# A change to a kernel

A Trainium2 kernel in raw Bass. Each change is traced through the code before it is run; then its result is given, and at the end why.

## The inputs

From the reference program:

~~~python
D_MODEL = 1024
BATCH = 1
SEQ = 512
DEPTH = 2
N_MIXERS = 2
HEAD_DIM = 64
N_HEADS = D_MODEL // HEAD_DIM
ATTN_WIDTH = N_HEADS * HEAD_DIM
ROPE_THETA = 10000.0
NORM_EPS = 1e-6
NSA_KV_HEADS = 2
NSA_GROUP = N_HEADS // NSA_KV_HEADS
NSA_KV_WIDTH = NSA_KV_HEADS * HEAD_DIM
NSA_BRANCHES = 3
CMP_LEN = 32
CMP_STRIDE = 16
CMP_HIDDEN = 256
SLC_LEN = 64
SLC_TOP = 16
WIN_LEN = 512
NSA_IN = ATTN_WIDTH + 6 * NSA_KV_WIDTH + ATTN_WIDTH + NSA_BRANCHES * N_HEADS
SLC_Q_BLOCK = 32
WIN_Q_BLOCK = 128
DIL_PATTERNS = ((128, 1), (512, 4), (2048, 16))
DIL_GROUP_HEADS = (N_HEADS - 2 * (N_HEADS // 3), N_HEADS // 3, N_HEADS // 3)
DIL_IN = 4 * ATTN_WIDTH
DIL_Q_BLOCK = 32
DEPTH_2 = 1
N_Q_HEADS = 8
N_KV_HEADS = 2
Q_PER_KV = N_Q_HEADS // N_KV_HEADS
ATTN_WIDTH_2 = N_Q_HEADS * HEAD_DIM
KV_WIDTH = N_KV_HEADS * HEAD_DIM
WINDOW = 128
ATTN_BLOCK = WINDOW
CONV_WIDTH = D_MODEL - ATTN_WIDTH_2
CONV_K = 3
IN_PROJ_WIDTH = ATTN_WIDTH_2 + 2 * KV_WIDTH + 3 * CONV_WIDTH
def setup_inputs(seed=0):
    out = dict(first_inputs(seed))
    for name, value in second_inputs(seed + 1).items():
        if name != "x":
            out[name + "_2"] = value
    return out
def setup_inputs(seed=0):
    import zlib
    import numpy as np
    out = dict(_drawn_inputs(seed))
    spreads = {}
    factors = {'norm_g': 5.637,
     'ada_b': 4.553,
     'nsa_pe_k': 8.0,
     'nsa_pe_v': 8.0,
     'nsa_ck_w1': 4.466,
     'nsa_ck_w2': 4.407,
     'norm1_g_2': 7.341,
     'q_norm_g_2': 8.0,
     'k_norm_g_2': 8.0,
     'sinks_2': 8.0,
     'attn_out_g_2': 8.0,
     'conv_out_g_2': 8.0,
     'norm2_g_2': 8.0,
     'peer_wq_2': 3.939,
     'peer_subkeys_2': 3.993,
     'peer_u_2': 4.387,
     'peer_v_2': 3.937}
    for name, (base, spread) in spreads.items():
        noise = np.random.default_rng([zlib.crc32(name.encode()), seed]).standard_normal(out[name].shape)
        drawn = base * np.exp(spread * noise) if base else spread * noise
        out[name] = jnp.asarray(drawn.astype(out[name].dtype))
    for name, factor in factors.items():
        out[name] = (out[name] * factor).astype(out[name].dtype)
    return out
~~~

## The kernel

This version passes the check below. Parts that the changes do not touch are left out, as marked.

~~~python
import math
from contextlib import ExitStack
import numpy as np
import concourse.bass as bass
from concourse import mybir
F32 = mybir.dt.float32
F32R = mybir.dt.float32r
U32 = mybir.dt.uint32
I32 = mybir.dt.int32
ALU = mybir.AluOpType
ACT = mybir.ActivationFunctionType
AX = mybir.AxisListType
P = 128
T = 512
D = 1024
TT = T // P
KD = D // P
DH = 64
HALF = DH // 2
NH = 16
NQ2, NKV2 = 8, 2
SCALE = DH ** -0.5
EPS = 1e-6
BIG = 1e30
N_CMP, CMP_PAD = 31, 32
CMP_H = 256
SPAN = 16
PH, PK, PTOP = 8, 128, 16
DIL_GROUPS = ((0, 6), (6, 11), (11, 16))
# ... lines 30 to 37 stand in the diff
             band129=2 * P, band128=2 * P, mcmp=TT * CMP_PAD, iota=P, iota16=PTOP,
             valid=TT)
CONST_FIRST = 2 * P
SMALL = dict(c=KD, c2=KD, ng0=KD, ng1=KD, fg=KD, n1g=KD, n2g=KD, adab=96, qg=1, kg=1,
             aog=4, cog=4, convw=12, sinks=NQ2, pek=16, pev=16, w2k=2 * DH, w2v=2 * DH, invf=1)
def offsets(widths):
    at, out = 0, {}
    for name, w in widths.items():
        out[name] = (at, at + w)
        at += w
    return out, at
CONST_AT, CONST_W = offsets(CONST)
SMALL_AT, SMALL_W = offsets(SMALL)
ADA6, ADA9, ADA12 = range(25, 29), (4, 5, 6, 7, 12, 13, 14, 15), (7, 8, 9, 10)
VALUES_TURN = (("cmp_w1", 2), ("vsw", 1), ("cmp_w1", 3), ("vsw", 1), ("cmp_w1", 3), ("vsw", 1))
def stream():
    order = []
    def load(name, count=1):
        order.extend([name] * count)
    load("ada", FIRST_PIECES)
    load("cmp_in", 2)
    load("ksw", 2)
    load("q", 8)
    for name, count in VALUES_TURN:
        load(name, count)
    load("z", 2)
    for _ in range(4):
        load("z")
        load("ada", 2)
    load("z", 2)
    load("ada", 40)
    load("nsa_out", 8)
    def with_modulation(pieces, units):
        for u, name in enumerate(pieces):
# ... lines 72 to 83 left out
PIECES = {name: [n for n, other in enumerate(STREAM) if other == name] for name in dict.fromkeys(STREAM)}
V_COLS = 2 * P + 3 * NH
RAW = ("ada", "cmp_w1", "subkeys")
def build(nc, w_stream, consts_in, small_dram, x_in, pos_in, perm_in, u_in, v_in, u_rows, out, gates_dram, gelu_dram):
    ctx = ExitStack()
    with ctx:
# ... lines 90 to 93 left out
        ps = ctx.enter_context(nc.psum_tensor("ps", [P, 8, 512], F32))
# ... lines 95 to 98 left out
        mod = sb("mod", [P, 96])
        amp = sb("amp", [P, 4, KD])
        csil = sb("csil", [P, 2, KD])
# ... lines 102 to 106 left out
        SLAB = RING_AT + R * PIECE
        sb("slab", [P, SLAB])
        slab_at = nc.sbuf_base - 4 * SLAB
        def place(name, at, shape, dt=F32):
# ... lines 111 to 116 left out
        ring = place("ring", RING_AT, [R, PIECE])
# ... lines 118 to 120 left out
        def S(name):
            a, b = SMALL_AT[name]
            return sml[:, a:b]
# ... lines 124 to 128 left out
                v = v.rearrange("p (a b) -> p a b", b=shape[1])
            elif len(shape) == 3:
                v = v.rearrange("p (a b c) -> p a b c", b=shape[1], c=shape[2])
            return v
        ident = C("ident")
        const_in, const_rest = sem("const_in"), sem("const_rest")
        x_loaded = sem("x_loaded")
        piece_in = [sem(f"piece_in{i}") for i in range(R)]
        piece_used = sem("piece_used")
        dve_step = sem("dve_step")
        counts = {"dve": 0}
        step_sem = {"dve": dve_step}
        def note(who, ins, n=1):
            ins.then_inc(step_sem[who], 1)
            counts[who] += 1
            return counts[who]
        class Work:
            asked = FIRST_PIECES
            used = 0
            hi = 0
            lo = 0
        split_of, n_split = {}, 0
        for n, name in enumerate(STREAM):
            if name not in RAW:
                split_of[n] = n_split
                n_split += 1
        split_list = sorted(split_of)
        raw_used = {}
        hi_done, lo_done = sem("hi_done"), sem("lo_done")
        ada_list = PIECES["ada"]
# ... lines 159 to 165 stand in the diff
        def used_of(n):
            return n - sum(a < n for a in ada_list)
        def ask_pieces(sp, upto):
            while Work.asked < min(upto, N_PIECES):
                n = Work.asked
                m = n - R
                if m >= FIRST_PIECES:
                    if m in split_of:
                        sp.wait_ge(lo_done, split_of[m] + 1)
                    elif m in ada_place:
                        sp.wait_ge(ada_used, ada_place[m] + 1)
                    else:
                        sp.wait_ge(piece_used, used_of(m + 1))
                sp.dma_start(ring[:, n % R, :], w_stream[n]).then_inc(piece_in[n % R], 16)
                Work.asked += 1
        def split_hi(act, n):
# ... lines 182 to 188 stand in the diff
        def split_lo(pool, n):
            i = split_of[n]
            assert i == Work.lo
            Work.lo += 1
            pool.wait_ge(hi_done, i + 1)
            pool.tensor_tensor(w_split[:, i % RS, 1, :], ring[:, n % R, :],
                               w_split[:, i % RS, 0, :].bitcast(F32), ALU.subtract).then_inc(lo_done, 1)
        def piece_ready(pe, n):
            while Work.used in ada_place:
                Work.used += 1
            assert n == Work.used, (n, Work.used)
            Work.used += 1
# ... lines 201 to 207 stand in the diff
            w = piece_ready(pe, n)
            for k in range(KD):
                if src_ready:
                    src_ready.wait(pe, k + 1)
                for a, b in HI_LO:
                    mm = pe.matmul(ps[:, bank, :], w[:, a, k * P:(k + 1) * P], src[b][:, k, :],
                                   start=(k + a + b == 0), stop=(k == KD - 1 and a == 1))
            mm.then_inc(piece_used, 1)
        def feature_group(pe, pieces, banks, src, src_ready, order=range(KD), between=None):
            w = {}
            half = KD // 2
            def product(at, j):
                for a, b in HI_LO:
                    k = order[at]
                    mm = pe.matmul(ps[:, banks[j], :], w[j][:, a, k * P:(k + 1) * P], src[b][:, k, :],
                                   start=(at + a + b == 0), stop=(at == KD - 1 and a == 1))
                return mm
            for at in range(half):
                src_ready.wait(pe, at + 1)
                for j in range(len(banks)):
                    if at == 0:
                        w[j] = piece_ready(pe, pieces[j])
                    product(at, j)
            if between:
                between(pe)
            for j in range(len(banks)):
                for at in range(half, KD):
                    if j == 0:
                        src_ready.wait(pe, at + 1)
                    mm = product(at, j)
                mm.then_inc(piece_used, 1)
        def token_unit(pe, pieces, bank, cols, chunks, src, tokens, bank_free, between=None):
            for k in range(KD):
                if k % chunks == 0:
                    if between:
                        between(pe, k // chunks)
                    w = piece_ready(pe, pieces[k // chunks])
                at = k % chunks * cols
                for i in range(TT):
                    if k == 0:
                        bank_free(pe, i)
                    for a, b in HI_LO:
                        mm = pe.matmul(ps[:, bank + i, 0:cols], src[b][:, k, tokens(i)], w[:, a, at:at + cols],
                                       start=(k + a + b == 0), stop=(k == KD - 1 and a == 1))
                if k % chunks == chunks - 1 or k == KD - 1:
                    mm.then_inc(piece_used, 1)
        def ada_piece(dve, j, sums):
# ... lines 255 to 274 stand in the diff
                dve.scalar_tensor_tensor(out=total, in0=block, scalar=c, in1=total,
                                         op0=ALU.mult, op1=ALU.add).then_inc(ada_used, 1)
        def ada_chunk(pe, chunk, sums, bank):
            pe.wait_ge(ada_used, (chunk + 1) * KD)
            for b in range(KD):
                col = chunk * KD + b
                mm = pe.matmul(ps[:, bank, col:col + 1], sums[:, chunk % sums.shape[1], b * P:(b + 1) * P],
                               C("ones")[:, 0:1], start=True, stop=True)
            mm.then_inc(ada_taken, 1)
        def ada_take(dve, chunk, bank):
            dve.wait_ge(ada_taken, chunk + 1)
            cols = slice(chunk * KD, (chunk + 1) * KD)
            dve.tensor_tensor(mod[:, cols], ps[:, bank, cols], S("adab")[:, cols], ALU.add)
        h_parts = (h_hi, h_lo)
        def keep_busy(pe, bank, n):
            for _ in range(n):
                pe.matmul(ps[:, bank, 3 * P:4 * P], ident, ident, start=True, stop=True)
        def tile_tokens(i):
            return slice(i * P, (i + 1) * P)
        def class_tokens(r):
            return slice(r, T, TT)
        def phase():
            return nc.Block()
        class Since:
            def __init__(self, sem, base):
                self.sem, self.base = sem, base
            def wait(self, eng, n):
                eng.wait_ge(self.sem, self.base + n)
        shared = {}
        def since(name, n):
            s, base = shared.get(name) or (sem(name), 0)
# ... lines 306 to 380 left out
        class ColumnNorm:
# ... lines 382 to 447 left out
            def dve_chain(self, dve, between=None):
                def cols(t, s):
                    return t[:, s * TT:(s + 1) * TT]
                self.summed.wait(dve, 1)
                n = note("dve", dve.tensor_scalar(cols(var, 0), ps[:, 7, 0:TT], 1.0 / D, EPS, ALU.mult, ALU.add))
                dve.wait_ge(dve_step, n)
                dve.scalar_tensor_tensor(out=cols(var, 0), in0=ps[:, 7, 2 * TT:3 * TT], scalar=1.0 / D, in1=cols(var, 0),
                                         op0=ALU.mult, op1=ALU.add).then_inc(self.varied.sem, 1)
                if self.sets == 2:
                    n = note("dve", dve.tensor_scalar(cols(var, 1), ps[:, 7, TT:2 * TT], 1.0 / D, None, ALU.mult))
                    dve.wait_ge(dve_step, n)
                    n = note("dve", dve.scalar_tensor_tensor(out=cols(var, 1), in0=ps[:, 7, 3 * TT:4 * TT],
                                                             scalar=1.0 / D, in1=cols(var, 1), op0=ALU.mult, op1=ALU.add))
                    dve.wait_ge(dve_step, n)
                if between:
                    between()
                self.rooted.wait(dve, 1)
                column_root(dve, cols(var, 0), cols(sdev, 0), ps[:, 7, 4 * TT:5 * TT], cols(rstd, 0))
                if self.sets == 2:
                    first = ps[:, 7, 5 * TT:6 * TT]
                    n = note("dve", dve.tensor_copy(first, cols(rstd, 0)))
                    dve.wait_ge(dve_step, n)
                    for _ in range(2):
                        n = note("dve", dve.tensor_tensor(cols(var, 1), cols(var, 1), first, ALU.mult))
                        dve.wait_ge(dve_step, n)
                    dve.tensor_scalar(cols(var, 1), cols(var, 1), EPS, None, ALU.add).then_inc(self.varied.sem, 1)
                    self.rooted.wait(dve, 2)
                    column_root(dve, cols(var, 1), cols(sdev, 1), ps[:, 7, 4 * TT:5 * TT], cols(rstd, 1))
                    n = note("dve", dve.tensor_tensor(cols(rstd, 1), cols(rstd, 1), first, ALU.mult))
                    dve.wait_ge(dve_step, n)
                dve.sem_inc(self.inverted.sem, 1)
            def pe_spread(self, pe):
                self.inverted.wait(pe, 1)
                for s in reversed(range(self.sets)):
                    for i in range(TT):
                        mm = pe.matmul(ps[:, self.banks[s], tile_tokens(i)],
                                       rstd[:, s * TT + i:s * TT + i + 1].to_broadcast([P, P]), ident,
                                       start=True, stop=True)
                mm.then_inc(self.spread.sem, 1)
# ... lines 487 to 491 left out
                                                 in1=ps[:, self.banks[-1], :], op0=ALU.mult,
                                                 op1=ALU.mult).then_inc(self.scaled.sem, 1)
                    if k >= 1:
                        self.upper.wait(dve, k)
                        dve.scalar_tensor_tensor(out=h_lo[:, k - 1, :], in0=ntmp[:, k - 1, :],
                                                 scalar=self.shifts[:, k - 1:k], in1=h_hi[:, k - 1, :].bitcast(F32),
                                                 op0=ALU.add, op1=ALU.subtract).then_inc(self.done.sem, 1)
            def dve_gain(self, dve):
                for k in range(KD):
                    dve.scalar_tensor_tensor(out=xT[:, k, :], in0=xT[:, k, :], scalar=self.gains[:, k:k + 1],
                                             in1=ps[:, self.banks[0], :], op0=ALU.mult,
                                             op1=ALU.mult).then_inc(self.gained.sem, 1)
            def act_upper(self, act):
                for k in range(KD):
                    self.scaled.wait(act, k + 1)
                    act.activation(h_hi[:, k, :], ntmp[:, k, :], ACT.Identity,
                                   bias=self.shifts[:, k:k + 1]).then_inc(self.upper.sem, 1)
        nsq, ntmp = area(0, KD, T), area(KD * T, KD, T)
        n0 = ColumnNorm(0, amp[:, 0, :], mod[:, 0:8], (5,), stored=True)
        small_in = sem("small_in")
        silu_done = sem("silu_done")
        mod0_done = sem("mod0_done")
        TWO_PI = (6.28125, 0.0019350051879882812, 3.019916050561733e-07)
        ada_sum0 = area(14336, 2, PIECE)
        units2 = [*PIECES["cmp_in"], *PIECES["ksw"], *PIECES["q"], *PIECES["vsw"], *PIECES["z"]]
        with phase() as block:
            @block.sync
            def _(sp):
                sp.dma_start(sml[:, :], small_dram).then_inc(small_in, 16)
                for k in range(0, KD, 4):
# ... lines 522 to 528 stand in the diff
            def _(act):
                act.wait_ge(small_in, 16)
                for i, name in enumerate(("c", "c2")):
                    act.activation(csil[:, i, :], S(name), ACT.Silu).then_inc(silu_done, 1)
                act.wait_ge(x_loaded, 32)
                n0.act_squares_stored(act)
                n0.act_root(act)
                split_hi(act, units2[0])
                split_hi(act, units2[1])
            @block.gpsimd
            def _(pool):
                pool.wait_ge(ada_used, 2 * KD)
                split_lo(pool, units2[0])
                split_lo(pool, units2[1])
# ... lines 543 to 556 stand in the diff
                dve.wait_ge(small_in, 16)
                dve.wait_ge(silu_done, 2)
# ... lines 559 to 573 stand in the diff
        def rope_parts(tag, n, raw, t1, t2, dst, cos, sin, bank0, raw_ready):
            rotated, cosed = since("rope_rotated", n), since("rope_cosed", n)
            sined, roped = since("rope_sined", n), since("rope_roped", n)
            def pe_part(pe, r):
                raw_ready(pe, r)
                if r >= 2:
                    sined.wait(pe, r - 1)
                pe.matmul(ps[:, bank0 + r % 2, :], C("rot"), raw(r), start=True, stop=True).then_inc(rotated.sem, 1)
            def pool_part(pool, r):
                raw_ready(pool, r)
                if r >= 2:
                    roped.wait(pool, r - 1)
                pool.tensor_tensor(t1[:, r % 2, :], raw(r), cos, ALU.mult).then_inc(cosed.sem, 1)
            def dve_part(dve, r):
                rotated.wait(dve, r + 1)
                if r >= 2:
                    roped.wait(dve, r - 1)
                dve.tensor_tensor(t2[:, r % 2, :], ps[:, bank0 + r % 2, :], sin, ALU.mult).then_inc(sined.sem, 1)
                cosed.wait(dve, r + 1)
                sined.wait(dve, r + 1)
                dve.tensor_tensor(dst(r), t1[:, r % 2, :], t2[:, r % 2, :], ALU.add).then_inc(roped.sem, 1)
            return pe_part, pool_part, dve_part, roped, sined
        class Halved:
            def __init__(self, done, whole):
                self.done, self.whole = done, whole
            def wait(self, eng, r):
                self.done.wait(eng, r + max(0, r - self.whole))
        def rope_direct(n, raw, t1, dst, bank, raw_ready, order=lambda r, x: x, halved=0):
            cosed, sined = since("rope_cosed", n), since("rope_sined", 4 * n)
            roped = Halved(since("rope_roped", n + halved), n - halved)
# ... lines 604 to 629 left out
        def evacuated(order, sems):
            def wait(eng, i):
                sems[order[i]].wait(eng, sum(o == order[i] for o in order[:i + 1]))
# ... lines 633 to 649 left out
        ev2 = {who: since("evacuated_" + who, order2.count(who)) for who in ("dve", "act")}
        left2 = evacuated(order2, ev2)
        h1_sum, h1_done, cmp_sum, cmp_zero = sem("h1_sum"), sem("h1_done"), sem("cmp_sum"), sem("cmp_zero")
        rope_nsa = rope_direct(10, lambda r: rp[:, r, :], rt1, lambda r: qr[:, r, :], lambda r: (r + 2) % 4,
                               lambda eng, r: left2(eng, r + 2))
# ... lines 655 to 678 left out
        with phase() as block:
            @block.sync
            def _(sp):
                ask_pieces(sp, PIECES["z"][-1] + 1 + R)
            @block.tensor
            def _(pe):
# ... lines 685 to 689 left out
                feature_group(pe, units2[0:2], (0, 1), h_parts, n0.done)
# ... lines 691 to 706 left out
                def taps_between(pe, piece):
                    taps(pe, (range(0, 2), range(2, 5), range(5, 8))[piece])
# ... lines 709 to 714 left out
                for g in range(2):
                    for ch in range(2):
                        pe.matmul(ps[g * DH:(g + 1) * DH, 6, 128:128 + N_CMP], S("w2k")[:, ch * DH:(ch + 1) * DH],
                                  h1[:, 0, ch, g * N_CMP:(g + 1) * N_CMP], start=(ch == 0), stop=(ch == 1))
                    for ch in range(2):
                        mm = pe.matmul(ps[0:N_CMP, 7, 128 + g * DH:128 + (g + 1) * DH],
                                       h1[:, 1, ch, g * N_CMP:(g + 1) * N_CMP],
                                       S("w2v")[:, ch * DH:(ch + 1) * DH], start=(ch == 0), stop=(ch == 1))
# ... lines 723 to 751 left out
                for u in range(15, 23):
# ... lines 753 to 756 left out
                    if u == 22:
                        pe.wait_ge(c_sub, TT)
                        ada_chunk(pe, 2, ada_sum2, 0)
# ... lines 760 to 773 left out
            def _(act):
# ... lines 775 to 788 left out
                n0.act_upper(act)
# ... lines 790 to 842 left out
            def _(pool):
# ... lines 844 to 846 left out
                n0.done.wait(pool, KD)
                pool.wait_ge(const_rest, 16)
                for u, n in enumerate(parted, 2):
# ... lines 850 to 872 left out
            def _(dve):
                n0.dve_scale(dve)
                for kv in range(2):
# ... lines 876 to 883 left out
                    for half, x in ((1, xc_late), (0, xc)):
                        taps = S("pek" if kv == 0 else "pev")[:, 8 * half:8 * half + 8]
# ... lines 886 to 902 left out
                def cmp_terms(i):
# ... lines 904 to 910 left out
                    v = note("dve", dve.tensor_reduce(cmx, terms, AX.X, ALU.max))
# ... lines 912 to 914 left out
                def cmp_finish(i):
# ... lines 916 to 918 left out
                    v = note("dve", dve.tensor_reduce(cden, by_head(pc[:, i % 2, :]), AX.X, ALU.add))
# ... lines 920 to 955 left out
        def attention(tag, block, units, work, finish, finish_pool=None, pe_filler=None, dve_filler=None, ask=0,
# ... lines 957 to 982 left out
            def wait_copied(eng, n):
                turn = int(n % CY == CY - 1)
                copied[turn].wait(eng, (n + 1) // CY if turn else n + 1 - (n + 1) // CY)
            def copy(n, eng):
                nb = len(units[n][3])
                t_done.wait(eng, n + 1)
                if n >= TB:
                    pv_done.wait(eng, n - TB + 1)
                src, dst = ps[:, 3 + n % 2, 0:nb * P], prt[:, n % TB, 0:nb * P]
                if n % CY < CY - 1:
                    eng.activation(dst, src, ACT.Copy).then_inc(copied[0].sem, 1)
                else:
                    eng.tensor_copy(dst, src).then_inc(copied[1].sem, 1)
            @block.sync
            def _(sp):
                ask_pieces(sp, ask)
            @block.tensor
            def _(pe):
                if pe_first:
                    pe_first(pe)
                for n in range(N + LP):
                    if n < N:
# ... lines 1005 to 1014 left out
                        for j, part in enumerate(k):
# ... lines 1016 to 1029 left out
                    if n >= LP:
# ... lines 1031 to 1035 left out
                        for b, v in enumerate(vb):
# ... lines 1037 to 1125 left out
        def nsa_act_filler(act, n, o_read):
# ... lines 1127 to 1130 left out
            elif n in OUT_AT:
                split_hi(act, out_e + OUT_AT.index(n))
        def nsa_pe_ready(pe, n):
            half, branch, i = groups[n // 8]
            if n % 8 == 0 and branch == 0 and (half, i) in turns:
                pe.wait_ge(turn_lo, turns.index((half, i)) + 1)
# ... lines 1137 to 1150 left out
        def nsa_finish_pool(pool, o_read):
# ... lines 1152 to 1154 left out
            for g, (half, branch, i) in enumerate(groups):
# ... lines 1156 to 1171 left out
        for n, b in enumerate(blocks):
# ... lines 1173 to 1179 left out
        def ada_pe_last(pe):
            for chunk in range(3, 5):
                ada_chunk(pe, 3 + chunk, ada_sum, 7)
        def ada_pe(pe, n):
            for chunk in range(3):
                last = (chunk + 1) * KD - 1
                if n == min(next(i for i, a in enumerate(ada_after) if a > last) + 2, len(nsa_units) - 1):
                    ada_chunk(pe, 3 + chunk, ada_sum, 7)
        with phase() as block:
            attention("nsa", block, nsa_units, WORK, nsa_finish, nsa_finish_pool, ada_pe, ada_dve,
                      ada_list[8 * KD - 1] + 1 + R, prob_at=WR_AT + (split_of[out_e] + 2) % RS * 2 * PIECE,
                      act_filler=nsa_act_filler, pe_ready=nsa_pe_ready, pe_last=ada_pe_last)
        def out_projection(tag, block, at, ready, gate_cols, dve_before, pe_before, act_before, norm,
# ... lines 1193 to 1195 left out
            def _(sp):
                ask_pieces(sp, at + KD + R)
# ... lines 1198 to 1246 left out
        with phase() as block:
            def dve5(dve):
# ... lines 1249 to 1257 left out
                dve.tensor_tensor(mod[:, 24:64], ps[:, 7, 24:64], S("adab")[:, 24:64], ALU.add).then_inc(e_mod, 1)
                dve.wait_ge(e_mod, 1)
                dve.scalar_tensor_tensor(out=amp[:, 1, :], in0=mod[:, 32:40], scalar=1.0, in1=S("ng1"),
                                         op0=ALU.add, op1=ALU.mult)
                v = note("dve", dve.scalar_tensor_tensor(out=amp[:, 2, :], in0=mod[:, 56:64], scalar=1.0, in1=S("n1g"),
                                                         op0=ALU.add, op1=ALU.mult))
                dve.wait_ge(dve_step, v)
                dve.tensor_tensor(amp[:, 2, :], amp[:, 2, :], S("fg"), ALU.mult)
            n1 = ColumnNorm(0, amp[:, 1, :], mod[:, 24:32], (6,))
# ... lines 1267 to 1270 left out
            out_projection("e", block, PIECES["nsa_out"][0], Since(e_lo, 0), mod[:, 16:24], dve5,
# ... lines 1272 to 1282 left out
        ev6 = {who: since("evacuated_" + who, order6.count(who)) for who in ("dve", "act")}
# ... lines 1284 to 1306 left out
        with phase() as block:
            @block.sync
            def _(sp):
                sp.dma_start(orders, perm_in).then_inc(orders_in, 16)
                sp.dma_start(pos_i, pos_in.partition_broadcast(P)).then_inc(pos_loaded, 16)
                ask_pieces(sp, units6[Z_FIRST] + 1 + R)
            @block.tensor
            def _(pe):
                keep_busy(pe, 3, 5)
                n1.pe_spread(pe)
                keep_busy(pe, 3, 7)
# ... lines 1318 to 1371 left out
            def _(dve):
                n1.dve_chain(dve)
# ... lines 1374 to 1428 left out
        def dil_dve_filler(dve, n):
            def step(ins):
                dve.wait_ge(dve_step, note("dve", ins))
            if n in DIL_ADA:
                ada_piece(dve, 8 * KD + DIL_ADA.index(n), ada_sum6)
            if n == POSITIONS_AT:
                dve.wait_ge(pos_loaded, 16)
                step(dve.tensor_copy(rope2[:, 0, :], pos_i))
                step(dve.tensor_scalar(ang, rope2[:, 0, :], S("invf"), None, ALU.mult))
# ... lines 1438 to 1442 left out
            if n in REDUCED_AT:
                i = REDUCED_AT[n]
                for j, part in enumerate(TWO_PI):
# ... lines 1446 to 1452 left out
        def dil_pe_last(pe):
            ada_chunk(pe, 8, ada_sum6, 0)
# ... lines 1455 to 1461 left out
        with phase() as block:
            dnmax, dden = attention("dil", block, dil_units, 20480, dil_finish, width=2 * P, CY=2,
                                    prob_at=20480 + 6 * 2 * P, ask=out_f + 1 + R,
# ... lines 1465 to 1490 left out
        with phase() as block:
# ... lines 1492 to 1516 left out
            def dve8(dve):
# ... lines 1518 to 1520 left out
                for g, (a, b) in enumerate(DIL_GROUPS):
                    v = note("dve", dve.tensor_reduce(own_q[:, 0, g, :], nview[:, :, a:b], AX.X, ALU.min))
                dve.wait_ge(dve_step, v)
                for g, (a, b) in enumerate(DIL_GROUPS):
# ... lines 1525 to 1535 left out
                for g, (a, b) in enumerate(DIL_GROUPS):
                    v = note("dve", dve.tensor_reduce(own_q[:, 1, g, :], shared_den[:, :, a:b], AX.X, ALU.add))
# ... lines 1538 to 1553 left out
                for a in range(2):
                    note("dve", dve.tensor_reduce(both[:, 0, a, 1:3, :], picked_t[:, 2 * a:2 * a + 2], AX.X, ALU.add))
                step(dve.tensor_reduce(both[:, 1, :, 0, :], picked_c.rearrange("p q i r -> p q r i"), AX.X, ALU.add))
                step(dve.tensor_reduce(low, both[:, :, 0].rearrange("p l g c -> p l c g"), AX.X, ALU.min))
# ... lines 1558 to 1561 left out
                step(dve.tensor_reduce(total_f, weight.rearrange("p l g c -> p l c g"), AX.X, ALU.add))
# ... lines 1563 to 1583 left out
            def pe8(pe):
# ... lines 1585 to 1597 left out
                keep_busy(pe, 4, 6)
# ... lines 1599 to 1616 left out
            n2 = ColumnNorm(0, amp[:, 2, :], mod[:, 48:56], (5, 4), S("fg"))
            out_projection("f", block, PIECES["dil_out"][0], Since(f_lo, 0), mod[:, 40:48], dve8, pe8, act8, n2,
# ... lines 1619 to 1632 left out
        ev9 = {who: since("evacuated_" + who, order9.count(who)) for who in ("dve", "act")}
# ... lines 1634 to 1640 left out
        rope_two = rope_parts("r9", 5, lambda r: qn9[:, r, :], rt91, rt92, lambda r: qr9[:, r, :],
                              rope2[:, 0, :], rope2[:, 1, :], 4, lambda eng, r: eng.wait_ge(q_norm, r + 1))
# ... lines 1643 to 1645 left out
        with phase() as block:
            @block.sync
            def _(sp):
                ask_pieces(sp, PIECES["cb"][-1] + 1 + R)
            @block.tensor
            def _(pe):
                keep_busy(pe, 3, 10)
                n2.pe_spread(pe)
                keep_busy(pe, 3, 7)
                feature_group(pe, units9[0:3], (0, 1, 2), h_parts, n2.done)
                for u in range(1, 18):
# ... lines 1657 to 1660 left out
                    if u in (12, 17):
                        rope_two[4].wait(pe, 5)
                        ada_chunk(pe, 9 + u // 17, ada_sum9, 5)
# ... lines 1664 to 1733 left out
            def _(dve):
                n2.dve_chain(dve)
                n2.dve_scale(dve)
                dve.tensor_scalar(neg_sink[:, :], S("sinks"), -1.0, None, ALU.mult)
# ... lines 1738 to 1758 left out
                for step9 in range(7):
# ... lines 1760 to 1764 left out
                    dve.scalar_tensor_tensor(out=qn9[:, r, :], in0=raw9[:, r, :],
                                             scalar=S("qg" if r < 4 else "kg"), in1=ps[:, 6 + r % 2, :],
# ... lines 1767 to 1777 left out
                for u in range(4):
                    left9(dve, 10 + u)
                    w = S("convw")
# ... lines 1781 to 1790 left out
                dve.wait_ge(ada_taken, 11)
                dve.tensor_tensor(mod[:, 72:88], ps[:, 5, 72:88], S("adab")[:, 72:88], ALU.add).then_inc(mod_taken, 1)
                dve.wait_ge(mod_taken, 1)
                dve.scalar_tensor_tensor(out=amp[:, 3, :], in0=mod[:, 80:88], scalar=1.0, in1=S("n2g"),
# ... lines 1795 to 1849 left out
        def win_dve_filler(dve, n):
            u = n // 2 - 3
            if n % 2 == 0 and 0 <= u < 4:
                dve.wait_ge(g_spread, 1)
                dve.scalar_tensor_tensor(out=conv_m[:, u, :], in0=conv[:, u, :], scalar=S("cog")[:, u:u + 1],
# ... lines 1855 to 1877 left out
        with phase() as block:
            def act11(act):
# ... lines 1880 to 1882 left out
                for u in range(4):
                    act.wait_ge(g_t, u + 1)
                    act.activation(h_hi[:, u, :], ps[:, u, :], ACT.Identity,
                                   scale=S("aog")[:, u:u + 1]).then_inc(g_hi, 1)
            def dve11(dve):
# ... lines 1888 to 1893 left out
                for u in range(4):
                    dve.wait_ge(g_hi, 4 + u + 1)
                    dve.scalar_tensor_tensor(out=h_lo[:, u, :], in0=ps[:, u, :], scalar=S("aog")[:, u:u + 1],
# ... lines 1897 to 1905 left out
            n3 = ColumnNorm(10240, amp[:, 3, :], mod[:, 72:80], (6,))
            out_projection("g", block, out_g, Since(g_lo, 0), mod[:, 64:72], dve11, None, act11, n3,
# ... lines 1908 to 1912 left out
        ev12 = {who: since("evacuated_" + who, order12.count(who)) for who in ("dve", "act")}
# ... lines 1914 to 1919 left out
        t_landed = [first_in[i] for i in (0, 1, 7)]
        scv = scs.rearrange("p (s q) k -> p s (q k)", q=4)
        with phase() as block:
            @block.sync
            def _(sp):
                ask_pieces(sp, N_PIECES)
                sp.wait_ge(piece_used, used_of(units12[15] + 1))
                for m in range(RAWS):
                    sp.dma_start(t_raw[:, m, :], u_in[m]).then_inc(t_landed[m], 16)
            @block.tensor
            def _(pe):
                keep_busy(pe, 3, 5)
                n3.pe_spread(pe)
                keep_busy(pe, 3, 7)
# ... lines 1934 to 1950 left out
            def out12(eng, who, u):
                if u < 16:
                    eng.wait_ge(piece_used, used_of(units12[u] + 1))
                    dst = qp[:, u, :]
                else:
                    eng.wait_ge(k_sum, u - 15)
                    s, i, q = (u - 16) // 8, (u - 16) // 2 % 4, u % 2
                    dst = scv[:, i * 4 + s * 2 + q, :]
                if who == "act":
                    eng.activation(dst, ps[:, u % 4, :], ACT.Copy).then_inc(ev12["act"].sem, 1)
                else:
                    eng.tensor_copy(dst, ps[:, u % 4, :]).then_inc(ev12["dve"].sem, 1)
# ... lines 1963 to 1977 left out
            def _(dve):
                n3.dve_chain(dve)
# ... lines 1980 to 2017 left out
        row_turn = [row_at[:j].count(row_at[j]) for j in range(SLOTS)]
# ... lines 2019 to 2037 left out
        gel_in, gate_in = [first_in[i] for i in (2, 6)], first_in[3:5]
        vrow_in = [Since(row_in[i], 16 * row_at.count(i)) for i in range(NBV)]
# ... lines 2040 to 2053 left out
        def lowered(eng, m):
            if on_dve(m):
                eng.wait_ge(t_lo_dve, (m - PK) // VB)
            else:
                eng.wait_ge(t_lo, sum(not on_dve(i) for i in range(m + 1)))
        def table_tile(m):
            return u_in[m] if m < PK else v_in[(m - PK) * P:(m - PK + 1) * P, :]
        with phase() as block:
            @block.sync
            def _(sp):
                def load(m):
                    if m >= RAWS:
                        lowered(sp, m - RAWS)
                    sp.dma_start(t_raw[:, m % RAWS, :], table_tile(m)).then_inc(t_landed[m % RAWS], 16)
                def weights_load(b):
                    s = b % 2
                    for i in range(2):
                        sp.wait_ge(e_stored[i], 16 * (VB // 2) * (b + 1))
                    if b >= 2:
                        sp.wait_ge(w_lo, b - 1)
                    sp.dma_start(gelb[:, s, :].rearrange("p (e t) -> p e t", t=NT), gelu_dram[b]).then_inc(gel_in[s], 16)
                    sp.dma_start(gateb[:, s, :].rearrange("p (c n) -> p c n", c=NCH),
                                 gates_dram[:, :, b * VB * CHUNK:(b + 1) * VB * CHUNK].rearrange("c p n -> p c n")
                                 ).then_inc(gate_in[s], 16)
                for m in range(RAWS, PK + RAWS):
                    load(m)
                    if m == PK:
                        for i in range(2):
                            sp.wait_ge(stored[i], 16 * (NCH // 2))
# ... lines 2083 to 2089 left out
                for i in range(KD // 2):
                    sp.wait_ge(x_final, 2 * i + 2)
                    sp.dma_start(out[:, 2 * i:2 * i + 2, :], xT[:, 2 * i:2 * i + 2, :]).then_inc(out_stored, 16)
                sp.wait_ge(out_stored, 16 * (KD // 2))
            @block.tensor
            def _(pe):
# ... lines 2096 to 2138 left out
                ada_chunk(pe, 11, ada_sum12, 2)
# ... lines 2140 to 2275 left out
            def _(dve):
# ... lines 2277 to 2295 left out
                def top16(src, scratch, values, index, n, us):
# ... lines 2297 to 2300 left out
                    for j in range(n):
                        note("dve", dve.max_index(index[:, j, 0:8], values[:, j, 0:8], src[:, j, :]))
# ... lines 2303 to 2309 left out
                    for j in range(n):
                        v = note("dve", dve.max_index(index[:, j, 8:16], values[:, j, 8:16], scratch[:, j, :]))
                        paced(us)
                    dve.wait_ge(dve_step, v)
                def topk(i):
# ... lines 2315 to 2333 left out
                    for j in range(2):
# ... lines 2335 to 2342 left out
                        step(dve.tensor_reduce(sel[:, j, :], prod.rearrange("p h k a -> p (h k) a"), AX.X, ALU.add))
                        paced(3.3)
                    dve.wait_ge(t_gate, i + 1)
                    step(dve.tensor_reduce(gsum, top, AX.X, ALU.add))
                    step(dve.reciprocal(gsum, gsum))
                    gate = g_tok if i == 0 else sel[:, 2, :]
                    gated = dve.tensor_tensor(gate.rearrange("p (h k) -> p h k", k=PTOP), top,
                                              gsum.unsqueeze(2).to_broadcast([P, PH, PTOP]), ALU.mult)
                    if i == 0:
                        step(gated)
                        step(dve.scalar_tensor_tensor(out=sel[:, 2, :], in0=sel[:, 0, :], scalar=float(PK),
                                                      in1=sel[:, 1, :], op0=ALU.mult, op1=ALU.add))
                        dve.tensor_copy(idx, sel[:, 2, :]).then_inc(idx_ready, 1)
                        dve.wait_ge(idx_ready, 1)
                    else:
                        gated.then_inc(t_sel, 1)
                        dve.wait_ge(t_sel, i)
                    paced(1.0)
                def hots(q):
                    t, r = P + q * QT, q % NQ
                    if q == 0:
                        dve.wait_ge(t_read, TT - 1)
                        dve.wait_ge(t_tr, TT - 1)
                    if q >= NQ:
                        dve.wait_ge(g_done, q - NQ + 1)
                    dve.tensor_tensor(hot_b[:, r, :].rearrange("p (t e) -> p t e", e=P),
                                      ps[:, 3, 0:P].unsqueeze(1).to_broadcast([P, QT, P]),
                                      selT[:, 1, t:t + QT].unsqueeze(2).to_broadcast([P, QT, P]),
                                      ALU.is_equal).then_inc(hot, 1)
                    paced(0.68)
                    for s in range(QT):
                        dve.tensor_scalar(hot_a[:, r * QT + s, :], ps[:, 3, 0:P], selT[:, 0, t + s:t + s + 1],
                                          selT[:, 2, t + s:t + s + 1], ALU.is_equal, ALU.mult).then_inc(hot, 1)
                    paced(1.64)
# ... lines 2377 to 2383 stand in the diff
                def weight_lower(b):
                    s = b % 2
                    dve.wait_ge(w_hi, b + 1)
                    dve.tensor_tensor(w_split[:, s, 1, :], gelb[:, s, :], w_split[:, s, 0, :].bitcast(F32),
                                      ALU.subtract).then_inc(w_lo, 1)
                def table_lower(m):
                    dve.wait_ge(t_hi, m + 1)
                    dve.tensor_tensor(t_split[:, m % RAWS, 1, :], t_raw[:, m % RAWS, :],
                                      t_split[:, m % RAWS, 0, :].bitcast(F32), ALU.subtract).then_inc(t_lo_dve, 1)
                def v_add(j):
                    acc = ps[:, 6:8, :].rearrange("p a b -> p (a b)")
                    vrow_in[j % NBV].wait(dve, 16 * (j // NBV + 1))
                    if j == 0:
                        dve.wait_ge(gelus, PK)
                        dve.tensor_scalar(acc, vrows[0], w_tok[:, 0:1], None, ALU.mult).then_inc(v_added, 1)
                    else:
                        dve.wait_ge(v_added, j)
                        dve.scalar_tensor_tensor(out=acc, in0=vrows[j % NBV], scalar=w_tok[:, j:j + 1], in1=acc,
                                                 op0=ALU.mult, op1=ALU.add).then_inc(v_added, 1)
                step(dve.tensor_copy(ps[:, 3, 0:P], C("iota")))
                dve.tensor_tensor(h_sum, h_hi[:, :, 0:P].bitcast(F32), h_lo[:, :, 0:P].bitcast(F32),
                                  ALU.add).then_inc(h_ready, 1)
                ada_take(dve, 11, 2)
                for i in range(TT):
                    topk(i)
                for q in range(QUADS):
                    hots(q)
                while Pace.dots < SLOTS:
                    dot(Pace.dots)
                    Pace.dots += 1
# ... lines 2414 to 2437 left out
                for k in range(KD):
                    dve.wait_ge(y_turned, k + 1)
                    dve.scalar_tensor_tensor(out=xT[:, k, :], in0=ps[:, (6, 0, 2, 4)[k % 4], :],
                                             scalar=mod[:, 88 + k:89 + k], in1=xT[:, k, :],
# ... lines 2442 to 2450 left out
        at = k % chunks * cols
# ... lines 2452 to 2499 left out
def small_arrays(x):
# ... lines 2501 to 2511 left out
    put("adab", columns(np.concatenate([x["ada_b"][0], x["ada_b"][1], x["ada_b_2"][0]])))
# ... lines 2513 to 2525 left out
def weight_stream(x):
# ... lines 2527 to 2544 left out
    for i, name in enumerate(("dq", "dk", "dv", "dz")):
# ... lines 2546 to 2551 left out
    for i, name in enumerate(("cb", "cc", "cu")):
# ... lines 2553 to 2557 left out
def kernel(**inputs):
# ... lines 2559 to 2562 left out
    arrays = {
        "w_stream": weight_stream(x),
# ... lines 2565 to 2582 left out
~~~

## The check

Each version is built for the chip and then run in the instruction-level simulator with its race detector on. The run must end, and the outputs must be finite and agree with the reference within bounds. A version can fail by a data race, a semaphore race, a deadlock, NaN or inf, wrong values, a read of memory that it has not written, or a refusal by the build. The simulator fills memory that was never written with NaN and refuses most reads of bytes that still belong to an earlier tile.

## Change 1, to the kernel above

~~~diff
--- before.py
+++ after.py
@@ -30,8 +30,9 @@
 R = 4
 RS = 3
 FIRST_PIECES = 16
-FIRST_GROUPS = (1, 1, 2, 3, 3, 3, 2, 1)
-BY_PE = 8
+FIRST_GROUPS = (1, 1, 2, 2, 2, 1, 2, 1)
+FIRST_SEM = (0, 1, "r0", "r1", 2, 2, 3, 3, 4, 4, 6, 6, "r2", "r3", 5, 7)
+BY_PE = (8, 10, 12, 15)
 PIECE = KD * P
 CHUNK = 48
 CONST = dict(ident=P, ones=P, rot=P, bones=P, cos=T, sin=T, causal=T, causal16=P,
@@ -159,7 +160,9 @@
         ada_place = {n: i for i, n in enumerate(ada_list)}
         ada_used = sem("ada_used")
         first_in = [sem(f"first_in{i}") for i in range(len(FIRST_GROUPS))]
-        first_of = [i for i, n in enumerate(FIRST_GROUPS) for _ in range(n)]
+        first_sem = [piece_in[int(i[1])] if i in ("r0", "r1", "r2", "r3") else first_in[i] for i in FIRST_SEM]
+        def first_landed(eng, j):
+            eng.wait_ge(first_sem[j], 16 * FIRST_SEM.count(FIRST_SEM[j]))
         first_at = [place(f"first{j}", at, [PIECE])[:, :] for j, at in enumerate(
             [HR_AT + i * PIECE for i in range(8)] + [8192 + i * PIECE for i in range(6)] + [16384, 17408])]
         ada_taken = sem("ada_taken")
@@ -182,7 +185,7 @@
             i = split_of[n]
             assert i == Work.hi
             Work.hi += 1
-            act.wait_ge(piece_in[n % R], 16 * (n // R + 1 - FIRST_PIECES // R))
+            act.wait_ge(piece_in[n % R], 16 * (n // R + 2 - FIRST_PIECES // R))
             if i >= RS:
                 act.wait_ge(piece_used, used_of(split_list[i - RS] + 1))
             act.activation(w_split[:, i % RS, 0, :], ring[:, n % R, :], ACT.Copy).then_inc(hi_done, 1)
@@ -201,7 +204,7 @@
             if n in split_of:
                 pe.wait_ge(lo_done, split_of[n] + 1)
                 return w_split[:, split_of[n] % RS, :, :]
-            pe.wait_ge(piece_in[n % R], 16 * (n // R + 1 - FIRST_PIECES // R))
+            pe.wait_ge(piece_in[n % R], 16 * (n // R + 2 - FIRST_PIECES // R))
             return ring[:, n % R, :]
         HI_LO = ((0, 0), (0, 1), (1, 0))
         def feature_unit(pe, n, bank, src, src_ready=None):
@@ -255,20 +258,20 @@
             piece, chunk, k = ada_list[j], j // KD, j % KD
             which = int(chunk >= 6)
             c = csil[:, which, k:k + 1]
-            if j == BY_PE:
+            if j in BY_PE:
                 dve.wait_ge(ada_used, j)
                 dve.sem_inc(ada_used, 1)
                 return
             if j < FIRST_PIECES:
-                dve.wait_ge(first_in[first_of[j]], 16 * FIRST_GROUPS[first_of[j]])
+                first_landed(dve, j)
                 block = first_at[j]
             else:
-                dve.wait_ge(piece_in[piece % R], 16 * (piece // R + 1 - FIRST_PIECES // R))
+                dve.wait_ge(piece_in[piece % R], 16 * (piece // R + 2 - FIRST_PIECES // R))
                 block = ring[:, piece % R, :]
             total = sums[:, chunk % sums.shape[1], :]
             if k == 0 and chunk >= 2:
                 dve.wait_ge(ada_taken, chunk - 1)
-            if k == 0 or j == BY_PE + 1:
+            if k == 0 or j == BY_PE[0] + 1:
                 dve.tensor_scalar(total, block, c, None, ALU.mult).then_inc(ada_used, 1)
             else:
                 dve.wait_ge(ada_used, j)
@@ -522,7 +525,7 @@
                     sp.dma_start(xT[:, k:k + 4, :], x_in[:, k:k + 4, :]).then_inc(x_loaded, 16)
                 sp.dma_start(cst[:, 0:CONST_FIRST], consts_in[:, 0:CONST_FIRST]).then_inc(const_in, 16)
                 for j in range(FIRST_PIECES):
-                    sp.dma_start(first_at[j], w_stream[ada_list[j]]).then_inc(first_in[first_of[j]], 16)
+                    sp.dma_start(first_at[j], w_stream[ada_list[j]]).then_inc(first_sem[j], 16)
                 ask_pieces(sp, FIRST_PIECES + R)
                 sp.dma_start(cst[:, CONST_FIRST:CONST_W], consts_in[:, CONST_FIRST:CONST_W]).then_inc(const_rest, 16)
             @block.scalar
@@ -543,14 +546,18 @@
             @block.tensor
             def _(pe):
                 pe.wait_ge(const_in, 16)
+                keep_busy(pe, 3, 14)
                 n0.pe_sums_stored(pe)
-                pe.wait_ge(first_in[first_of[BY_PE]], 16 * FIRST_GROUPS[first_of[BY_PE]])
+                ada_chunk(pe, 0, ada_sum0, 4)
                 pe.wait_ge(silu_done, 1)
-                for b in range(KD):
-                    pe.matmul(ps[:, 4, 32 + b:33 + b], first_at[BY_PE][:, b * P:(b + 1) * P],
-                              csil[:, 0, BY_PE - KD:BY_PE - KD + 1], start=True, stop=True)
-                ada_chunk(pe, 0, ada_sum0, 4)
-                n0.pe_spread(pe)
+                for j in BY_PE:
+                    first_landed(pe, j)
+                    for b in range(KD):
+                        at = (2 + BY_PE.index(j)) * KD + b
+                        pe.matmul(ps[:, 6, at:at + 1], first_at[j][:, b * P:(b + 1) * P],
+                                  csil[:, 0, j - KD:j - KD + 1], start=True, stop=True)
+                    if j == 10:
+                        n0.pe_spread(pe)
                 ada_chunk(pe, 1, ada_sum0, 6)
             @block.vector
             def _(dve):
@@ -559,15 +566,16 @@
                 def pieces(js):
                     for j in js:
                         ada_piece(dve, j, ada_sum0)
-                pieces(range(11))
-                n0.dve_chain(dve, lambda: pieces(range(11, 13)))
-                pieces(range(13, FIRST_PIECES))
+                pieces(range(KD))
+                n0.dve_chain(dve, lambda: pieces(range(KD, 10)))
+                pieces(range(10, FIRST_PIECES))
                 dve.wait_ge(ada_taken, 1)
                 dve.tensor_tensor(mod[:, 0:8], ps[:, 4, 0:8], S("adab")[:, 0:8], ALU.add).then_inc(mod0_done, 1)
-                dve.tensor_tensor(mod[:, 8:16], ps[:, 4, 32:40], S("adab")[:, 8:16], ALU.add).then_inc(mod0_done, 1)
+                dve.wait_ge(ada_taken, 2)
+                dve.tensor_reduce(mod[:, 8:16], ps[:, 6, KD:(2 + len(BY_PE)) * KD].rearrange("p (g b) -> p b g", b=KD),
+                                  AX.X, ALU.add).then_inc(mod0_done, 1)
                 dve.wait_ge(mod0_done, 2)
-                dve.wait_ge(ada_taken, 2)
-                dve.tensor_tensor(mod[:, 8:16], ps[:, 6, 8:16], mod[:, 8:16], ALU.add).then_inc(mod0_done, 1)
+                dve.tensor_tensor(mod[:, 8:16], mod[:, 8:16], S("adab")[:, 8:16], ALU.add).then_inc(mod0_done, 1)
                 dve.wait_ge(mod0_done, 3)
                 dve.scalar_tensor_tensor(out=amp[:, 0, :], in0=mod[:, 8:16], scalar=1.0, in1=S("ng0"),
                                          op0=ALU.add, op1=ALU.mult).then_inc(mod0_done, 1)
@@ -2377,7 +2385,7 @@
                 def weigh(b):
                     s = b % 2
                     dve.wait_ge(gel_in[s], 16 * (b // 2 + 3))
-                    dve.wait_ge(gate_in[s], 16 * (b // 2 + 4))
+                    dve.wait_ge(gate_in[s], 16 * (b // 2 + 3))
                     gel = gelb[:, s, :].rearrange("p (e c t) -> p e c t", e=VB, t=CHUNK)
                     dve.tensor_tensor(gel, gel, gateb[:, s, :].rearrange("p (c e t) -> p e c t", e=VB, t=CHUNK),
                                       ALU.mult).then_inc(weighed, 1)
~~~

### Trace

1. The diff, hunk by hunk.
   - Constants: `FIRST_GROUPS` is reshaped, `FIRST_SEM` is new, and `BY_PE` becomes (8, 10, 12, 15).
   - `first_sem`/`first_landed`: four of the sixteen first loads now signal `piece_in[0..3]` instead of `first_in`.
   - `split_hi`, `piece_ready`, `ada_piece`: the `piece_in` targets rise by 16. `ada_piece` skips four pieces and starts chunk 1's sum at j = 9.
   - Sync: the first loads increment `first_sem[j]`.
   - Tensor: 14 `keep_busy` matmuls in bank 3, chunk 0 earlier, four direct pieces into bank 6 columns 16 to 47, and `pe_spread` after j = 10.
   - Vector: the piece ranges move, and `mod[:, 8:16]` comes from a `tensor_reduce` over bank 6 columns 8 to 47.
   - `weigh`: the `gate_in` target drops by 16.

2. Counts of the first loads. `FIRST_SEM` names 0, 1, 5 and 7 once, 2, 3, 4 and 6 twice, and r0 to r3 once each. That is 4 + 8 + 4 = 16 entries. `FIRST_GROUPS` (1,1,2,2,2,1,2,1) agrees with the numbered ones. Each grouped wait asks for the full total: j = 6 waits for 32 on `first_in[3]`, which is pieces 6 and 7 together. The numbered entries close.

3. Later reuse of `first_in`. `t_landed` takes 0, 1 and 7, with base 16 before and after. `gel_in` takes 2 and 6, with base 32 before and after, and its first wait is 16*3 = 48. `gate_in` takes 3 and 4, whose base falls from 48 to 32, so the first wait becomes 48. The last hunk fits. `first_in[5]` has no later use in the printed lines.

4. Later `piece_in` targets. Piece 16 waits for 16*(4+2-4) = 32, made of 16 from first piece 2 and 16 from ring piece 16. Piece 20 waits for 48. Piece 19 on `piece_in[3]` waits for 32, from piece 13 plus its own. As totals these are right: 32 needs both loads complete.

5. Is the smaller wait on those semaphores unambiguous? `first_landed(dve, 2)` does `eng.wait_ge(piece_in[0], 16*1)`, since `FIRST_SEM.count("r0")` is 1. The Sync engine issues pieces 0 to 15 and then `ask_pieces(sp, FIRST_PIECES + R)` at once. For n = 16, m = 12, and `if m >= FIRST_PIECES` is false, so no wait is issued. The same holds for n = 17, 18 and 19 (m = 13, 14, 15). So `sp.dma_start(ring[:, 0, :], w_stream[16]).then_inc(piece_in[0], 16)` can be in flight while piece 2's load is too.
   No line in the Sync stream waits for piece 2 to land or for its consumer to pass before piece 16 is issued.

6. Does the shared issuing queue order the increments? The Trainium skill's DMA page states that completion is not FIFO per issuing engine. It also says that two DMAs in flight on one semaphore let a wait pass on the later one's early engine increments before the earlier data has landed. Here a count of 16 can be, for instance, 15 from piece 2 and 1 from piece 16. DVE would then read `first_at[2]` with one engine's part unlanded.
   The old code kept first loads on `first_in`, and `ask_pieces` holds back each later ring load until the slot's earlier piece has been consumed, so neither had this overlap.

7. The other three. `first_landed(dve, 3)` waits for 16 on `piece_in[1]`, also fed by piece 17. `first_landed(pe, 12)` waits for 16 on `piece_in[2]`, also fed by piece 18. `first_landed(dve, 13)` waits for 16 on `piece_in[3]`, also fed by piece 19. Pieces 12 and 18 are six loads apart in issue, so overlap is plausible. All four waits can be met by different increments.

8. Deadlock in the first block? PE order is stored sums, chunk 0, pieces 8 and 10, spread, pieces 12 and 15, chunk 1. DVE runs pieces 0 to 7, giving `ada_used` 8 and releasing chunk 0. `dve_chain` needs the sums, which PE issues earlier. Its `between` handles j = 8 (wait 8, then 9) and j = 9 (`tensor_scalar`, giving 10), then the root and `inverted`. PE's spread waits only on that. Afterwards j = 10 waits 10 and makes 11, j = 11 accumulates to 12, j = 12 makes 13, j = 13 and 14 accumulate to 15, and j = 15 makes 16. Chunk 1 waits 16. No cycle.

9. Values of chunk 1. DVE sums pieces 9, 11, 13 and 14. PE handles 8, 10, 12 and 15 with `csil` columns 0, 2, 4 and 7. Columns `at` are 16+b, 24+b, 32+b and 40+b, with chunk 1 in 8 to 15. The view "p (g b) -> p b g" over 8:48 has five groups, so the reduction over g gives the eight totals. `S("adab")` is then added in place after `mod0_done` reaches 2. The arithmetic closes.

10. Bank 6 ordering. DVE reads it only after `ada_taken` 2, which is incremented by the last chunk 1 matmul. The skill says matmuls complete in program order, so the four direct products are done. Every one-column product uses start=True and none accumulates, so cleared bits change no data. The spread goes to bank 5. `keep_busy` writes bank 3 from `ident`, loaded under `const_in`. No collision appears.

11. Does skipping pieces free their memory too early? `ada_used` counts a skipped piece without PE having read it, and Pool's `split_lo` waits `ada_used` 16. The place of `w_split` against `first_at[15]` (17408) lies in omitted lines, so no finding rests on it.

12. Weighing. The counts, values and bank order hold. The printed lines leave four waits of 16 on semaphores that a second unordered DMA also raises. The earliest is DVE's j = 2 against ring piece 16. It does not need a particular schedule to be ambiguous, though a simulator completing one queue strictly in order could let it through. The forecast is a semaphore race, reported at one of the `piece_in` waits in the first block.

Verdict before the run: it fails with a semaphore race (chance of passing: 25 in 100).

### Result

The version failed with a semaphore race.

~~~text
SemaphoreRace: DVE (I-245) waits for semaphore $103 piece_in0 >= 16, which can be met by SP (I-79) (incremented it to 16) and also by SP (I-93) (incremented it to 32): on hardware the wait may pass after either.
~~~

## Trying a fix

Step 5 found this fault, and step 7 its three siblings. I-79 is likely the load of first piece 2 and I-93 that of ring piece 16. The repair tried here is to put each ring load behind the landing of the first piece on its semaphore. `ask_pieces` issues all four.

~~~diff
--- before.py
+++ after.py
@@ -180,4 +180,6 @@
                     else:
                         sp.wait_ge(piece_used, used_of(m + 1))
+                else:
+                    sp.wait_ge(piece_in[n % R], 16)
                 sp.dma_start(ring[:, n % R, :], w_stream[n]).then_inc(piece_in[n % R], 16)
                 Work.asked += 1
~~~

For n = 16 to 19, m is 12 to 15, so the new branch runs exactly four times. Each ring increment then follows the 16 that the waits on pieces 2, 3, 12 and 13 count, which makes those waits safe. No total changes, and Sync waits only for loads it has already issued, so no cycle arises. The remaining risk is a second fault in left-out lines, such as the reuse of `first_in` or the overlap of step 11. Chance of passing: 84 in 100.

The patched version passed the check.

The run confirms that the four waits end the race and that no fault behind it stops this check; the patched version was not run on a chip. The patch cures the fault. It gives up the overlap of ring loads 16 to 19 with the first loads on their semaphores, and the `const_rest` load queues behind those waits. Keeping these four first loads off `piece_in`, with the raised `piece_in` targets lowered by 16, would be another place to mend.

## Why change 1 failed

For a wait for at least a count, an uncounted increment is safe when it is ordered after the wait, or after the increments that were counted; here it was ordered after neither. That is the checker's rule. Before the change, first loads had semaphores of their own, and the first ring load on each `piece_in` was the only one until its consumer had passed. On a chip, the Trainium skill's DMA page supports the rule: part of `first_at[2]` could be read before it landed (not run).

The trace in hindsight. The forecast was right. Step 5 decided it, and step 6 added the DMA page's warning. One hedge proved needless: step 12 says the fault "does not need a particular schedule to be ambiguous", yet adds that a simulator completing one queue in order "could let it through"; the checker reported the ambiguity even with the increments at 16 and then 32. Step 11 left its question open because the lines are left out, and said so; the patched version's pass raised no fault there, and bears out steps 8 to 10, for the simulator only.

To carry over. When several DMA loads increment one semaphore, look at each wait on it for the loads that the wait does not count. Each of those must be ordered after that wait or after the increments that it counts; queue order on one issuing engine does not supply that. A wait for the full total of all the loads in flight, as on the grouped `first_in`, needs no order between them.
